# A change to a kernel

A Trainium2 kernel in Tile. Each change is traced through the code before it is run; then its result is given, and at the end why.

## The inputs

From the reference program:

~~~python
D_MODEL = 1024
BATCH = 1
SEQ = 1024
DEPTH = 1
D_RNN = D_MODEL
RNN_BLOCKS = 8
RNN_BLOCK_W = D_RNN // RNN_BLOCKS
CONV_RNN = 4
RG_LRU_C = 8.0
DIFF_HEADS = 4
DIFF_HEAD_DIM = 64
DIFF_QK = DIFF_HEADS * 2 * DIFF_HEAD_DIM
DIFF_WIDTH = DIFF_HEADS * 2 * DIFF_HEAD_DIM
FOX_HEADS = 8
FOX_HEAD_DIM = 64
FOX_WIDTH = FOX_HEADS * FOX_HEAD_DIM
N_BUCKETS = 32
MAX_EXACT = N_BUCKETS // 2
MAX_DISTANCE = 128
Q_BLOCK = 128
D_FF = ((8 * D_MODEL // 3 + 127) // 128) * 128
CONV_FFN = 3
N_BRANCH = 3
EPS = 1e-6
IN_WIDTHS = (D_RNN, D_RNN, DIFF_QK, DIFF_QK, DIFF_WIDTH, FOX_WIDTH, FOX_WIDTH, FOX_WIDTH, FOX_HEADS, N_BRANCH * D_MODEL)
N_IN = int(sum(IN_WIDTHS))
IN_SPLITS = tuple(int(v) for v in np.cumsum(IN_WIDTHS)[:-1])
MIX_WIDTH = 2 * D_MODEL
SSD_WIDTH = MIX_WIDTH // 2
SSD_HEAD_DIM = 64
SSD_HEADS = SSD_WIDTH // SSD_HEAD_DIM
SSD_GROUPS = 2
SSD_HEADS_PER_GROUP = SSD_HEADS // SSD_GROUPS
SSD_STATE = 128
SSD_CONV = 4
SSD_CHUNK = 128
HGRN_WIDTH = MIX_WIDTH // 4
def setup_inputs(seed=0):
    out = dict(first_inputs(seed))
    for name, value in second_inputs(seed + 1).items():
        if name != "x":
            out[name + "_2"] = value
    return out
def setup_inputs(seed=0):
    import zlib
    import numpy as np
    out = dict(_drawn_inputs(seed))
    spreads = {}
    factors = {'rg_b_r': 64.0,
     'rg_b_i': 55.795,
     'diff_lq1': 8.0,
     'diff_subln_g': 4.408,
     'gate_b': 8.0,
     'norm2_g': 4.648,
     'ffn_conv_b': 4.464,
     'ssd_d_2': 2.671}
    for name, (base, spread) in spreads.items():
        noise = np.random.default_rng([zlib.crc32(name.encode()), seed]).standard_normal(out[name].shape)
        drawn = base * np.exp(spread * noise) if base else spread * noise
        out[name] = __import__('jax').numpy.asarray(drawn.astype(out[name].dtype))
    for name, factor in factors.items():
        out[name] = (out[name] * factor).astype(out[name].dtype)
    return out
~~~

## The kernel

This version passes the check below. Parts that the changes do not touch are left out, as marked.

~~~python
import math
from contextlib import ExitStack, contextmanager
from itertools import chain, islice
import numpy as np
import concourse.bass as bass
import concourse.tile as tile
from concourse import mybir
F32 = mybir.dt.float32
F32R = mybir.dt.float32r
I32 = mybir.dt.int32
AF = mybir.ActivationFunctionType
ALU = mybir.AluOpType
AX = mybir.AxisListType
PSUM = bass.MemoryType.PSUM
DRAM = bass.MemoryType.DRAM
P = 128
T = 1024
NT = 8
D = 1024
# ... lines 20 to 31 left out
        return math.trunc(v / q) * q
    a = cut(math.pi / 2, 11)
    b = cut(math.pi / 2 - a, 11)
    return a, b, math.pi / 2 - a - b
def constants():
    i = np.arange(P)
    oh = np.zeros((32, T), np.float32)
    for n in range(T):
        oh[bucket(T - 1 - n), n] = 1.0
    mk = np.zeros((7, P, P), np.int32)
    for lv in range(7):
        b = 64 >> lv
        mk[lv] = (i[:, None] // (2 * b) == i[None, :] // (2 * b)) & (i[:, None] % (2 * b) < b) & (i[None, :] % (2 * b) >= b)
    eye = np.eye(P, dtype=np.float32)
    return {
        "ident": eye,
        "onehot": oh,
        "flip": np.ascontiguousarray(eye[::-1]),
        "cmask": np.where(i[:, None] >= i[None, :], 0.0, 1e30).astype(np.float32),
        "hmask": mk,
        "triu": np.where(i[:, None] <= i[None, :], 0.0, -3e38).astype(np.float32),
    }
class K:
    def __init__(s, tc, I, C, ctx):
        s.tc, s.nc, s.I, s.C, s.ctx = tc, tc.nc, I, C, ctx
        pool = lambda name, bufs, **k: ctx.enter_context(tc.tile_pool(name=name, bufs=bufs, **k))
        s.cst = pool("cst", 1)
        s.small = pool("small", 4)
# ... lines 60 to 84 stand in the diff
        for c in main:
            owed += c * ratio
            while owed > 0:
                got = next(fill, None)
                if got is None:
                    break
                owed -= got
        for _ in fill:
            pass
    def consts(s):
        nc = s.nc
        s.ident = s.cst.tile([P, P], F32, name="ident")
        s.mh = s.cst.tile([P, 1], F32, name="mh")
        nc.gpsimd.memset(s.mh, -0.5)
        s.one = s.cst.tile([P, 1], F32, name="one")
        nc.gpsimd.memset(s.one, 1.0)
    VEC = [
        ("rnn_conv_w", 32), ("rnn_conv_b", 8), ("rg_b_r", 8), ("rg_b_i", 8), ("rg_a", 8),
        ("gate_b", 24), ("diff_subln_g", 1),
        ("ffn_conv_w", 132), ("ffn_conv_b", 44),
        ("ssd_conv_w_2", 48), ("ssd_conv_b_2", 12), ("ssd_norm_w_2", 8), ("hgrn_norm_w_2", 4),
        ("s5_norm_w_2", 4), ("hgrn_lower_bounds_2", 4), ("s5_glu_b_2", 8), ("s5_d_2", 4),
    ]
    def vectors(s, vp):
        nc = s.nc
        rows = sum(r for _, r in s.VEC)
        nb = (rows + P - 1) // P
        s.cv = s.cst.tile([P, nb * P], F32, name="cv")
        s.col = {}
        raw = vp.tile([P, nb, P], F32, name="vraw")
        nc.gpsimd.memset(raw, 0.0)
        at = 0
# ... lines 117 to 128 left out
        for b in range(nb):
            t = s.tt()
# ... lines 131 to 136 left out
        raw = s.wp.tile(shape, F32, name=s.nm("wr"), tag="wr", bufs=s.NW[0])
        s.nc.sync.dma_start(out=raw, in_=src)
        return raw
    def wload(s, src, shape, raw=None):
        raw = raw or s.wraw(src, shape)
        hi = s.wp.tile(shape, F32R, name=s.nm("wh"), tag="wh", bufs=s.NW[1])
        lo = s.wp.tile(shape, F32R, name=s.nm("wl"), tag="wl", bufs=s.NW[2])
        return s.split(raw, hi, lo, s.weng)
    NW = (3, 4, 4)
    def wc(s, src, c0, n=P, raw=None):
        return s.wload(src[:, :, c0 : c0 + n], [P, src.shape[1], n], raw)
# ... lines 148 to 162 left out
        ps = ps[:, half * 512 : half * 512 + 512]
# ... lines 164 to 168 left out
    def proj_c(s, ps, w, H, m=P):
# ... lines 170 to 181 left out
    def proj_cy(s, ps, w, H, m=P):
# ... lines 183 to 186 left out
            for f, h, l in ((slice(0, 512), H[0], H[2]), (slice(512, 1024), H[1], H[3])):
                s.mm(ps[:m, f], a, h[:, k, :], k == 0, False)
                s.mm(ps[:m, f], a, l[:, k, :], False, False)
                s.mm(ps[:m, f], b, h[:, k, :], False, k == nk - 1)
            if k % 2:
                yield 2.6
    def proj_t(s, ps, w, H, t):
        h, l = (H[0], H[2]) if t < 4 else (H[1], H[3])
        c = (t % 4) * P
        for i, (k, whi, wlo) in enumerate(w):
            st, sp = i == 0, i == len(w) - 1
            a, b = h[:, k, c : c + P], l[:, k, c : c + P]
            s.mm(ps, a, whi, st, False)
            s.mm(ps, a, wlo, False, False)
            s.mm(ps, b, whi, False, sp)
    def slot(s, b=False, shape=(P, 8, 512)):
        return (s.hb if b else s.hp).tile(list(shape), F32R, name=s.nm("H"), tag="H")
    def newH(s):
        return [s.slot() for _ in range(4)]
    def rstd(s, ss, n, cols=1):
        nc = s.nc
        v = s.small.tile([P, cols], F32, name=s.nm("var"), tag=f"var{cols}")
        r = s.small.tile([P, cols], F32, name=s.nm("rstd"), tag=f"rstd{cols}")
        nc.gpsimd.tensor_scalar(out=v, in0=ss, scalar1=1.0 / n, scalar2=EPS, op0=ALU.mult, op1=ALU.add)
        for c in range(cols):
            nc.gpsimd.tensor_tensor(out=r[:, c : c + 1], in0=v[:, c : c + 1], in1=s.mh, op=ALU.pow)
        return r
    def to_H(s, xn, H, t, new=None):
# ... lines 215 to 221 stand in the diff
            for k in range(n):
                nc.tensor.transpose(ps[:, k * P : (k + 1) * P], xn[:, (k0 + k) * P : (k0 + k + 1) * P], s.ident)
            ps = ps.rearrange("p (k c) -> p k c", c=P)
            o = hi[:, k0 : k0 + n, c : c + P]
            nc.scalar.activation(o, ps, AF.Copy)
            nc.vector.tensor_tensor(out=lo[:, k0 : k0 + n, c : c + P], in0=ps, in1=o.bitcast(F32), op=ALU.subtract)
    def bcast(s, pool, src, n, name, bufs=1):
        t = pool.tile([P, n], F32, name=s.nm(name), tag=name, bufs=bufs)
        s.nc.sync.dma_start(out=t, in_=src.partition_broadcast(P))
        return t
    def norm(s, xt, G, pool, tag="xn", bufs=2):
        nc = s.nc
        xn = pool.tile([P, D], F32, name=s.nm("xn"), tag=tag, bufs=bufs)
        ss = s.sm("ssq")
        nc.scalar.activation(xn, xt, AF.Square, accum_out=ss)
        r = s.rstd(ss, D)
        nc.vector.scalar_tensor_tensor(out=xn, in0=xt, scalar=r, in1=G, op0=ALU.mult, op1=ALU.mult)
        return xn
    def stage_h1(s, p, bias):
        nc = s.nc
        w_in = s.I["w_in"][0].rearrange("(k p) c -> p k c", p=P)
        H = s.newH()
        G = None
        s.pre = []
        for t in range(NT):
            xt = p.tile([P, D], F32, name=s.nm("x"), tag="x", bufs=4)
            nc.sync.dma_start(out=xt, in_=s.I["x"][0, t * P : (t + 1) * P, :])
            if t == 0:
# ... lines 250 to 259 stand in the diff
            s.proj_h(ps, w, H, 1)
        return H
    def gates(s, p, H, out):
        nc = s.nc
        w_in = s.I["w_in"][0].rearrange("(k p) c -> p k c", p=P)
        gb = s.cst.tile([P, 24], F32, name="gbh")
        nc.vector.tensor_scalar(out=gb, in0=s.cv[:, s.col["gate_b"] : s.col["gate_b"] + 24], scalar1=0.5, scalar2=None, op0=ALU.mult)
        for j in range(24):
            w = s.wc(w_in, 5128 + j * P)
            ps = s.pp()
            yield from s.proj_cy(ps, w, H)
            g = p.tile([P, T], F32, name=s.nm("g"), tag="g", bufs=2)
            nc.scalar.activation(g, ps, AF.Tanh, bias=gb[:, j : j + 1], scale=0.5)
            nc.sync.dma_start(out=out[j], in_=g)
            yield 0.0
    def rnn(s, p, H, out, gates):
        nc = s.nc
        w_in = s.I["w_in"][0].rearrange("(k p) c -> p k c", p=P)
        v = lambda n: p.tile([P, 8], F32, name=n, bufs=1)
        av = s.cv[:, s.col["rg_a"] : s.col["rg_a"] + 8]
        sp = s.softplus(av, -1.0, lambda: p.tile([P, 8], F32, name=s.nm("sp"), tag=s.nm("sp")))
        nsp8, sp8 = v("nsp8"), v("sp8")
        nc.vector.tensor_scalar(out=sp8, in0=sp, scalar1=8.0, scalar2=None, op0=ALU.mult)
        nc.vector.tensor_scalar(out=nsp8, in0=sp, scalar1=-8.0, scalar2=None, op0=ALU.mult)
        gw = []
        for n in ("rg_w_r", "rg_w_i"):
            raw = p.tile([P, 8, P], F32, name=n + "raw", tag="a2", bufs=1)
            nc.sync.dma_start(out=raw, in_=s.I[n][0].rearrange("n c d -> c n d"))
            gw.append(s.split(raw, p.tile([P, 8, P], F32R, name=n + "h", bufs=1), p.tile([P, 8, P], F32R, name=n + "l", bufs=1)))
        big = lambda n, b, dt=F32: p.tile([P, T], dt, name=s.nm(n), tag=n, bufs=b)
        def conv(j):
            if j < 2:
                ps = s.pre[j][0]
            else:
                ps = s.pp()
                s.proj_c(ps, s.wc(w_in, j * P), H)
# ... lines 296 to 302 left out
        def ri(j, x):
            res = []
            for (wh, wl), bias in zip(gw, ("rg_b_r", "rg_b_i")):
                ps = s.pp()
# ... lines 307 to 328 left out
        def gate(j, r, h):
            ps = s.pp()
            s.proj_c(ps, s.wc(w_in, 1024 + j * P), H)
# ... lines 332 to 335 left out
        for g in range(5):
# ... lines 337 to 342 left out
            if g == 0:
                for _ in islice(gates, 5):
                    pass
# ... lines 346 to 374 left out
    def lam_and_bias(s, p, TBd):
# ... lines 376 to 382 left out
        for hf in range(2):
            t = s.tt()
# ... lines 385 to 391 left out
        for h in range(4):
# ... lines 393 to 396 left out
            for hf in range(2):
                t = s.tt()
# ... lines 399 to 414 left out
    def qk(s, p, w, H, scale, tag, res):
        nc = s.nc
        ps = s.pp()
# ... lines 418 to 421 left out
        for c, (r, o) in enumerate((halves, halves[::-1])):
            if l is not None:
                nc.scalar.activation(h[o, c, :], ps[r], AF.Copy, scale=scale)
            nc.scalar.activation(h[r, c, :], ps[r], AF.Copy, scale=scale)
            nc.vector.scalar_tensor_tensor(out=h[o, c, :] if l is None else l[r], in0=ps[r], scalar=scale, in1=h[r, c, :].bitcast(F32), op0=ALU.mult, op1=ALU.subtract)
        res.append((h, l))
    def att_proj(s, p, H, u, R):
        w_in = s.I["w_in"][0].rearrange("(k p) c -> p k c", p=P)
        base, i = (2048, u) if u < 4 else (3584, u - 4)
        res = []
        yield from s.qk(p, s.wc(w_in, base + i * P), H, -0.125, "q", res)
        yield from s.qk(p, s.wc(w_in, base + 512 + i * P), H, 1.0, "k", res)
        q, k = res
        if u % 2 == 0:
            s.V = [p.tile([P, NT, P], F32, name=s.nm("v"), tag="v", bufs=3) for _ in range(2)]
            w = s.wt(w_in, base + 1024 + i * P)
            for t in range(0, NT, 2):
                ps = s.pp()
# ... lines 440 to 455 left out
    def transpose_row(s, pt, w, nk):
        nc = s.nc
        for b0 in range(0, nk // P, 4):
            nb = min(4, nk // P - b0)
            t = s.tt()
            for b in range(nb):
                nc.tensor.transpose(t[:, b * P : b * P + P], w[:, (b0 + b) * P : (b0 + b + 1) * P], s.ident)
            t3 = t.rearrange("p (b c) -> p b c", c=P)
            if b0 == 0:
                nc.scalar.activation(pt[:, b0 : b0 + nb, :], t3[:, :nb, :], AF.Copy)
            else:
                nc.vector.tensor_copy(pt[:, b0 : b0 + nb, :], t3[:, :nb, :])
    def sm(s, n):
        return s.small.tile([P, 1], F32, name=s.nm(n), tag=n)
    def diff_steps(s, p, R, u, tb, nlam, g8, out):
        nc = s.nc
        q, k, v = R[u]
        def first(i, res):
            nk = (i + 1) * P
            E, S = [], []
            for c in range(2):
                ps = s.ss()
# ... lines 478 to 491 left out
        def second(i, e, r0, res):
# ... lines 493 to 495 left out
            o = s.tt()
            for b in range(i + 1):
                nc.tensor.matmul(out=o[:, :P], lhsT=pt[:, b, :], rhs=v[:, b, :], start=b == 0, stop=b == i)
            ob = p.tile([P, P], F32, name=s.nm("ob"), tag="ob", bufs=2)
            ssq = s.sm("ssqo")
            nc.scalar.activation(ob, o[:, :P], AF.Square, scale=r0, accum_out=ssq)
            rs = s.rstd(ssq, P)
            nc.vector.tensor_scalar(out=ob, in0=o[:, :P], scalar1=r0, scalar2=rs, op0=ALU.mult, op1=ALU.mult)
            res += [i, ob]
            yield 0.22 * (i + 1)
        def third(i, ob):
            t = s.tt()
            nc.tensor.transpose(t[:, :P], ob, s.ident)
# ... lines 509 to 528 left out
    def fox_forget(s, p, gp, H, out):
        nc = s.nc
        w_in = s.I["w_in"][0].rearrange("(k p) c -> p k c", p=P)
        ps = s.pp()
        s.proj_c(ps, s.wc(w_in, 5120, 8), H, 8)
# ... lines 534 to 539 left out
        rows = d.rearrange("h (c t) -> (h c) t", t=P)
        nc.sync.dma_start(out=d, in_=z)
        parts = wide()[:64].rearrange("p (n t) -> p n t", t=P)
        at = iter(range(NT))
        take = lambda: parts[:, next(at), :]
        x = take()
        nc.sync.dma_start(out=x, in_=rows)
# ... lines 547 to 553 left out
    def fox_steps(s, p, R, u, mask, csum, out):
# ... lines 555 to 557 left out
        for a in range(2):
            nb = p.tile([P, T], F32, name=s.nm("nb"), tag="nb", bufs=2)
            nc.sync.dma_start(out=nb, in_=csum[(u - 4) * 2 + a].partition_broadcast(P))
            nc.vector.tensor_scalar(out=nb, in0=nb, scalar1=-1.0, scalar2=None, op0=ALU.mult)
            NB.append(nb)
        def first(i, out):
            nk = (i + 1) * P
            res = []
            for a in range(2):
                ps = s.ss()
# ... lines 568 to 580 left out
            out += [i, res]
        def second(i, res, out):
            ob = p.tile([P, P], F32, name=s.nm("ob"), tag="ob", bufs=2)
            pts = []
            for e, _ in res:
                pt = p.tile([P, NT, P], F32, name=s.nm("pt"), tag="pt", bufs=2)
                s.transpose_row(pt, e, (i + 1) * P)
                pts.append(pt)
                yield 0.11 * (i + 1)
            o = s.tt()
            for a, (pt, (_, r0)) in enumerate(zip(pts, res)):
                oa = o[:, a * 64 : a * 64 + 64]
                for b in range(i + 1):
                    nc.tensor.matmul(out=oa, lhsT=pt[:, b, :], rhs=v[:, b, a * 64 : a * 64 + 64], start=b == 0, stop=b == i)
                nc.vector.tensor_scalar(out=ob[:, a * 64 : a * 64 + 64], in0=oa, scalar1=r0, scalar2=None, op0=ALU.mult)
                yield 0.22 * (i + 1)
            out += [i, ob]
        def third(i, ob):
            t = s.tt()
            nc.tensor.transpose(t[:, :P], ob, s.ident)
            yT = p.tile([P, P], F32, name=s.nm("yT"), tag="yT", bufs=2)
            nc.scalar.activation(yT, t[:, :P], AF.Copy)
            nc.sync.dma_start(out=out[:, i * P : i * P + P], in_=yT)
        yield from s.stages(first, second, third)
    def stage_branches(s, YR, YD, YF, G, MR, TBd):
        nc = s.nc
        GATES = (4, 3, 4, 2, 4, 3, 3, 0)
        with ExitStack() as x:
# ... lines 609 to 615 stand in the diff
                    s.vectors(vp)
                    for _ in bias:
                        pass
                gates = s.gates(gp, H, G)
# ... lines 620 to 626 stand in the diff
                g8 = c1.tile([P, 1], F32, name="g8")
                nc.vector.tensor_scalar(out=g8, in0=s.vec("diff_subln_g"), scalar1=1.0 - (0.8 - 0.6 * math.exp(0.0)), scalar2=None, op0=ALU.mult)
                p = x.enter_context(s.tc.tile_pool(name="att", bufs=1))
                s.pend = [None, None]
                R = {}
                for _ in s.att_proj(p, H, 0, R):
                    pass
                for u in range(8):
                    if u < 4:
                        tb = p.tile([P, T], F32, name=s.nm("tb"), tag="nb", bufs=2)
                        nc.sync.dma_start(out=tb, in_=TBd[u])
                        main = s.diff_steps(p, R, u, tb, s.nlam, g8, YD[u])
                    else:
                        main = s.fox_steps(p, R, u, mask, csum, YF[u - 4])
                    if u == 7:
                        main = chain(main, s.behind(), s.behind())
                    def fill():
                        if u == 1:
                            yield s.fox_forget(p, gp, H, csum)
                        if u < 7:
                            yield from s.att_proj(p, H, u + 1, R)
                        yield from islice(gates, 5 * GATES[u])
                        if u == 7:
                            yield from s.merge_rnn(gp, G, YR, YD, MR)
                    n = 10.4 * (GATES[u] + (2 if u < 7 else 8) + (2 if u in (1, 3, 5) else 0) + (1 if u == 1 else 0))
                    s.weave(main, fill(), n / (24.0 if u < 4 else 36.0))
    def merge_rnn(s, p, G, YR, YD, MR):
        nc = s.nc
# ... lines 655 to 662 left out
        for d in range(NT):
            w = s.wc(src, d * P)
            g = big()
            nc.sync.dma_start(out=g, in_=G[d])
            ps = s.pp()
# ... lines 668 to 671 left out
    def load_Y(s, p, Y, bufs):
        y4 = [s.slot(False, (P, 2, 4, 512)) for _ in range(2)]
# ... lines 674 to 680 left out
    def merge(s, p, m, G, MR, Yt, YF, M):
        nc = s.nc
        nk = 4
        for b, wn in enumerate(("w_br_diff", "w_br_fox"), 1):
# ... lines 685 to 689 left out
            for d in range(NT):
                w = s.wc(src, d * P)
                g = p.tile([P, T], F32, name=s.nm("gl"), tag="g", bufs=3)
                nc.sync.dma_start(out=g, in_=G[b * 8 + d])
                if b == 1:
                    nc.sync.dma_start(out=m[:, d, :], in_=MR[d])
                ps = s.pp()
# ... lines 697 to 705 left out
    def wout(s, p, M, x2, H):
# ... lines 707 to 711 left out
        for c in range(2):
            w = s.wt(src, c * 256)
            for t in range(0, NT, 4):
                ps = s.pp().rearrange("p (t c) -> p t c", c=256)
# ... lines 716 to 721 left out
        xn = None
        late = []
        for t in range(NT):
            if t < NT:
                ps = s.pp()
# ... lines 727 to 729 left out
            if t:
                if t % 4 == 1:
                    H[t // 4], H[2 + t // 4] = (s.slot() for _ in range(2))
                if t < NT - 1:
                    s.to_H(xn, H, t - 1)
            if t < NT - 2:
                xn = s.norm(x2[:, t, :], G2, p, "g", 3)
            else:
                late.append(s.norm(x2[:, t, :], G2, s.wp, "wr", s.NW[0]))
# ... lines 739 to 742 left out
    def defer(s, H, late):
        def rest(new):
            for t, xn in enumerate(late, NT - len(late)):
                s.to_H(xn, H, t, new)
        s.rest = rest
    def stage_ffn(s, H, x2, x3, H3out=True):
# ... lines 749 to 752 left out
        with ExitStack() as x:
            p = x.enter_context(s.tc.tile_pool(name="ff", bufs=2))
# ... lines 755 to 757 left out
            def ups(g):
                act = s.slot(True, (P, 2, 2, T))
                for j in range(2):
                    f = 2 * g + j
                    U = []
                    for off in (0, NF):
                        ps = s.pp()
                        if f == off:
                            w = s.wc(up, 0, P, s.raw)
                            s.proj_h(ps, w, H, 0)
                            s.rest(s.ss)
                            s.proj_h(ps, w, H, 1)
                        else:
                            s.proj_c(ps, s.wc(up, (off + f) * P), H)
# ... lines 772 to 782 left out
            def downs(gs, acts):
# ... lines 784 to 787 left out
                rows, late = [], []
                for t in range(NT):
                    ps = s.ss()
                    tk = slice(t * P, t * P + P)
                    for j in range(n1 + 1):
                        if last and t > 1 and j == 2:
                            if t % 4 == 2:
                                H3[t // 4], H3[2 + t // 4] = (s.slot() for _ in range(2))
                            s.to_H(rows[t - 2], H3, t - 2)
# ... lines 797 to 805 left out
                    if last:
                        xf = s.norm(x2[:, t, :], Gf, p, "u", 4)
                        nc.sync.dma_start(out=x3[t], in_=xf)
                        if t < NT - 2:
                            rows.append(s.norm(xf, Gp, p, "u", 4))
                        else:
                            late.append(s.norm(xf, Gp, s.wp, "wr", s.NW[0]))
# ... lines 813 to 836 left out
    def ts(s, out, a, s1, op0, s2=None, op1=None):
        if op1 is None:
# ... lines 839 to 925 left out
    def s5_prep(s, p):
        nc = s.nc
        I = s.I
        new = lambda n, sh, tag=None: p.tile([P] + sh, F32, name="p_" + n, tag="p_" + (tag or n))
# ... lines 930 to 932 left out
        lr, li = new("lr", [16]), new("li", [16])
        for i, o in enumerate((lr, li)):
            t = s.pp()
# ... lines 936 to 938 left out
        step = new("step", [16])
# ... lines 940 to 942 left out
        br, bi = new("br", [16, 16], "W0"), new("bi", [16, 16], "W1")
        for o, n in ((br, "s5_b_re_2"), (bi, "s5_b_im_2")):
            nc.sync.dma_start(out=o, in_=I[n][0].rearrange("(q g) p h -> (g p) q h", g=2))
        cr, nci = new("cr", [16, 16]), new("nci", [16, 16])
        craw = new("craw", [4, 2, 64], "st")
        for o, n, sign in ((cr, "s5_c_re_2", 1.0), (nci, "s5_c_im_2", -1.0)):
# ... lines 949 to 951 left out
            t = s.pp()
# ... lines 953 to 959 left out
        mag, ang = new("mag", [16]), new("ang", [16])
# ... lines 961 to 965 left out
        PR, PI_ = new("PR", [16, 9]), new("PI", [16, 9])
        tm = new("tm", [16, 9])
# ... lines 968 to 978 left out
        f1, f2 = new("f1", [16]), new("f2", [16])
        for i in range(9):
            a, b = (new(n, [16], t) for n, t in zip((f"ph{i}", f"pi{i}"), (("nr", "den"), ("t1", "cor"), (None, None))[min(i, 2)]))
# ... lines 982 to 989 left out
        TB = [[new(f"T{k}{j}", [16, n]) for j in range(2)] for k, n in enumerate((16, 8))]
# ... lines 991 to 998 left out
        nr, den, cor, coi, t1 = (new(n, [16]) for n in ("nr", "den", "cor", "coi", "t1"))
# ... lines 1000 to 1014 left out
        bbr, bbi = new("bbr", [16, 16]), new("bbi", [16, 16])
        tb = new("tb", [16, 16], "tw")
        bq = lambda X: X.unsqueeze(2).to_broadcast([P, 16, 16])
        s.cmul(bbr, bbi, bq(cor), bq(coi), br, bi, tb)
        zero = new("zero", [7 * 16], "tw")
# ... lines 1020 to 1023 left out
        def products(part):
# ... lines 1025 to 1031 left out
            CA = [p.tile([P, 2, 9, 16], F32, name=s.nm("p_CA"), tag=f"p_CA{j}") for j in range(2)]
# ... lines 1033 to 1042 left out
        W, CA = products(0)
        yield 0.3
        for part in range(8):
# ... lines 1046 to 1049 left out
            t = s.pp()
# ... lines 1051 to 1056 left out
            t = s.pp()
# ... lines 1058 to 1063 left out
            TC = [p.tile([P, 2, 8, 16], F32, name=s.nm("p_TC"), tag=f"p_W{j}") for j in range(2)]
# ... lines 1065 to 1074 left out
            if part < 7:
                W, CA = products(part + 1)
            yield 0.3
            yield 0.3
    def s5_core(s, p, H, YH, YL):
        nc = s.nc
        w_in = s.I["w_in_2"][0].rearrange("(k p) c -> p k c", p=P)
# ... lines 1082 to 1084 left out
        def front(i):
            ps = s.pp()
            w = s.wc(w_in, 4624 + i * P, P, s.raw if i == 0 else None)
# ... lines 1088 to 1102 left out
        def core(i, UT):
            G, CA, TC = four("G", [2, 4, P], "GK", 2), four("CA", [2, 4, P], "CA"), four("TC", [2, 4, P], "TC")
            for o, d in ((G, s.s5G), (CA, s.s5CA), (TC, s.s5T)):
                nc.sync.dma_start(out=o, in_=d[i])
            xx = [s.tt(), s.tt()]
            for q in range(4):
                for g2 in range(2):
                    r = slice(g2 * 64, g2 * 64 + 64)
                    for j in range(2):
                        nc.tensor.matmul(out=xx[j][r, q * P : q * P + P], lhsT=G[:, j, q, r], rhs=UT[:, 2 * q + g2, :], start=True, stop=True)
# ... lines 1113 to 1135 left out
        def back(i, UT, KI, CA, S):
            ysb = four("ysb", [8, P], "a", 3)
            for g2 in range(2):
                t = s.tt()
# ... lines 1140 to 1171 left out
    def s5_gate(s, H, gate):
        w_in = s.I["w_in_2"][0].rearrange("(k p) c -> p k c", p=P)
        for c in range(2):
            w = s.wt(w_in, 5136 + c * 256)
            for t in range(0, NT, 2):
                ps = s.tt().rearrange("p (t c) -> p t c", c=256)
# ... lines 1178 to 1181 left out
    def s5_glu(s, p, gate, YH, YL, MIX):
        nc = s.nc
        I = s.I
# ... lines 1185 to 1188 left out
        for t in range(NT):
            ps = s.pp()
# ... lines 1191 to 1202 left out
            ss = s.sm("ssq")
            nc.scalar.activation(v[:, 512:], v[:, :512], AF.Square, accum_out=ss)
            r = s.rstd(ss, 512)
            nc.vector.scalar_tensor_tensor(out=v[:, :512], in0=v[:, :512], scalar=r, in1=W5, op0=ALU.mult, op1=ALU.mult)
            nc.sync.dma_start(out=MIX[t][:, 1536:2048], in_=v[:, :512])
    def stage_hgrn(s, H, MIX):
        nc = s.nc
        I = s.I
        w_in = I["w_in_2"][0].rearrange("(k p) c -> p k c", p=P)
        with ExitStack() as x:
            c1 = x.enter_context(s.tc.tile_pool(name="hgc", bufs=1))
            p = x.enter_context(s.tc.tile_pool(name="hg", bufs=1))
# ... lines 1215 to 1229 left out
            def front(hd):
                ps = s.pp()
                s.proj_c(ps, s.wc(w_in, 2576 + hd * P), H)
# ... lines 1233 to 1235 left out
                ps = s.pp()
                s.proj_c(ps, s.wc(w_in, 3088 + hd * P), H)
# ... lines 1238 to 1246 left out
            def values(hp):
                out = []
                for c0, func in ((3600, AF.Copy), (4112, AF.Silu)):
                    w = s.wt(w_in, c0 + hp * 256)
                    dst = p.tile([P, NT, 256], F32, name=s.nm("vg"), tag=f"vg{c0}", bufs=s.nvg)
                    for t in range(NT):
                        ps = s.pp()
# ... lines 1254 to 1259 left out
            def levels(hd):
# ... lines 1261 to 1263 left out
                for c in range(0, NT, 4):
                    t = s.tt()
# ... lines 1266 to 1270 left out
                for lv in range(7):
# ... lines 1272 to 1281 left out
                    for c in range(0, NT, 4):
                        t = s.tt()
# ... lines 1284 to 1288 left out
            def across(hd):
                q, k, cum, A = QK.pop(hd)
# ... lines 1291 to 1301 left out
                for c in range(0, NT, 4):
                    t = s.tt()
# ... lines 1304 to 1307 left out
                ob = p.tile([P, NT, P], F32, name=s.nm("ob"), tag="ob")
                S = None
                for c in range(NT):
                    vc = V[:, c, :]
                    o = s.tt()
# ... lines 1313 to 1315 left out
                    if c < NT - 1:
                        st = s.tt()
# ... lines 1318 to 1324 left out
                    ss = s.sm("ssq")
                    nc.scalar.activation(ob[:, c, :], o[:, :P], AF.Square, accum_out=ss)
                    r = s.rstd(ss, P)
                    nc.vector.scalar_tensor_tensor(out=ob[:, c, :], in0=o[:, :P], scalar=r, in1=GS[:, c, :], op0=ALU.mult, op1=ALU.mult)
                    yield 0.8
                nc.sync.dma_start(out=MIX[:, :, 1024 + hd * P : 1024 + hd * P + P].rearrange("t p d -> p t d"), in_=ob)
            s.nvg = 1
            for _ in front(0):
                pass
            z = s.ssd_z(p, H, s.z_d)
            for _ in islice(z, 6):
                pass
            s.weave(levels(0), values(0), 42.0 / 16)
            s.weave(across(0), front(1), 21.0 / 7)
            s.weave(levels(1), chain(front(2), s.ssd_dt(p, H, s.CL, s.CD, s.ac_d)), 31.0 / 16)
            s.weave(across(1), islice(z, 6), 15.0 / 7)
            s.weave(levels(2), values(1), 42.0 / 16)
            s.weave(across(2), front(3), 21.0 / 7)
            s.weave(levels(3), islice(z, 8), 21.0 / 16)
            s.weave(across(3), z, 12.0 / 7)
    def ssd_z(s, p, H, z_d):
        w_in = s.I["w_in_2"][0].rearrange("(k p) c -> p k c", p=P)
        for c in range(4):
            w = s.wt(w_in, c * 256)
            for t in range(NT):
                ps = s.pp()
# ... lines 1351 to 1353 left out
                s.nc.sync.dma_start(out=z_d[t][:, c * 256 : c * 256 + 256], in_=zt)
                yield 2.6
    def ssd_xbc(s, p, H, xs_d, bc_d, bt_d):
        nc = s.nc
        w_in = s.I["w_in_2"][0].rearrange("(k p) c -> p k c", p=P)
        for j in range(12):
            ps = s.pp()
            w = s.wc(w_in, 1024 + j * P)
# ... lines 1362 to 1369 left out
            if j >= 8:
                nc.sync.dma_start(out=bc_d[:, :, j - 8, :].rearrange("c p t -> p c t"), in_=xc.rearrange("p (c t) -> p c t", t=P))
            if j < 10:
                xt = p.tile([P, NT, P], F32, name=s.nm("sxt"), tag="sxt", bufs=2)
                for c in range(0, NT, 4):
                    t = s.tt()
                    for q in range(4):
                        nc.tensor.transpose(t[:, q * P : q * P + P], xc[:, (c + q) * P : (c + q + 1) * P], s.ident)
                    nc.scalar.activation(xt[:, c : c + 4, :], t.rearrange("p (a b) -> p a b", b=P), AF.Copy)
                o = xs_d[:, :, j * P : j * P + P] if j < 8 else bt_d[:, :, (j - 8) * P : (j - 7) * P]
                nc.sync.dma_start(out=o.rearrange("t p d -> p t d"), in_=xt)
            yield 11.0
    def ssd_dt(s, p, H, CL, CD, ac_d):
        nc = s.nc
        w_in = s.I["w_in_2"][0].rearrange("(k p) c -> p k c", p=P)
        new = lambda n, sh: p.tile(sh, F32, name="dt_" + n)
        ps = s.pp()
        s.proj_c(ps, s.wc(w_in, 2560, 16), H, 16)
        z16 = new("z16", [16, T])
# ... lines 1389 to 1391 left out
        z = new("z", [P, P])
        nc.sync.dma_start(out=z, in_=zd)
        col = new("col", [16, 2])
        nc.sync.dma_start(out=col[:, 0:1], in_=s.I["ssd_dt_bias_2"].rearrange("o h -> h o"))
        nc.sync.dma_start(out=col[:, 1:2], in_=s.I["ssd_a_log_2"].rearrange("o h -> h o"))
        rep = new("rep", [16, 16, NT])
        nc.vector.tensor_copy(rep, s.ident[:16, :16].unsqueeze(2).to_broadcast([16, 16, NT]))
        t = s.tt()
        nc.tensor.matmul(out=t[:, :2], lhsT=rep.rearrange("p h c -> p (h c)"), rhs=col, start=True, stop=True)
        ba = new("ba", [P, 2])
        nc.vector.tensor_copy(ba, t[:, :2])
        a = new("a", [P, 1])
# ... lines 1404 to 1406 left out
        dt = s.softplus(z, 1.0, lambda: new(s.nm("sp"), [P, P]))
        ac, de, ea = new("ac", [P, P]), new("de", [P, P]), new("ea", [P, P])
        s.ts(de, dt, a, ALU.mult)
        nc.vector.tensor_tensor_scan(ac, s.one.to_broadcast([P, P]), de, 0.0, ALU.mult, ALU.add)
        nc.sync.dma_start(out=ac_d, in_=ac)
# ... lines 1412 to 1414 left out
        t = s.tt()
        for i, X in enumerate((dt, ac, de, ea)):
            nc.tensor.transpose(t[:, i * P : i * P + P], X, s.ident)
        nc.vector.tensor_copy(CL.rearrange("p i c -> p (i c)"), t)
        nc.vector.tensor_copy(z, ea[:, P - 1 : P].to_broadcast([P, P]))
        t = s.tt()
        nc.tensor.matmul(out=t[:, :P], lhsT=z, rhs=s.ident, start=True, stop=True)
        nc.vector.tensor_copy(CD, t[:, :P])
        yield 8.0
    def ssd_chunks(s, p, CL, CD, ac_d, xs_d, z_d, bc_d, bt_d, MIX):
        nc = s.nc
        I = s.I
        big = lambda n, b: p.tile([P, 1024], F32, name=s.nm(n), tag=n, bufs=b)
        hc = lambda X: X.rearrange("p (h c) -> p h c", c=NT)
        col = lambda i, c, n: hc(CL[:, i, :])[:, :, c].unsqueeze(2).to_broadcast([P, 16, n])
        h3 = lambda X, n: X.rearrange("p (h n) -> p h n", n=n)
        cs = {}
        def load(c):
            BC = p.tile([P, 4, P], F32, name=s.nm("sBC"), tag="sBC", bufs=2)
            nc.sync.dma_start(out=BC, in_=bc_d[c])
            M = p.tile([P, 16, P], F32, name=s.nm("sM"), tag="sM", bufs=2)
            nc.sync.dma_start(out=M, in_=ac_d.rearrange("(h c) t -> c h t", c=NT)[c].partition_broadcast(P))
            xs, zt = big("sxs", 2), big("szt", 2)
            nc.sync.dma_start(out=xs, in_=xs_d[c])
            Bt = p.tile([P, 256], F32, name=s.nm("sBt"), tag="sBt", bufs=2)
            nc.sync.dma_start(out=Bt, in_=bt_d[c])
            nc.sync.dma_start(out=zt, in_=z_d[c])
            return M, BC, xs, Bt, zt
        def bc(BC):
            t = s.tt()
# ... lines 1445 to 1449 left out
        def prep(c, SC, M, BC, xs, Bt, zt):
            for h in range(16):
                nc.vector.scalar_tensor_tensor(out=M[:, h, :], in0=M[:, h, :], scalar=hc(CL[:, 1, :])[:, h, c : c + 1], in1=tri, op0=ALU.add, op1=ALU.min)
# ... lines 1453 to 1463 left out
        d16 = s.bcast(p, I["ssd_d_2"][0], 16, "sd")
# ... lines 1465 to 1469 left out
        for c in range(NT):
# ... lines 1471 to 1473 left out
            yd = s.ss()
# ... lines 1475 to 1481 left out
            if c:
                yo = s.ss()
# ... lines 1484 to 1492 left out
            if c < NT - 1:
                st = s.ss()
# ... lines 1495 to 1499 left out
                else:
                    nc.gpsimd.tensor_tensor(out=h3(H2, 64), in0=h3(Hs, 64), in1=hc(CD)[:, :, c].unsqueeze(2).to_broadcast([P, 16, 64]), op=ALU.mult)
# ... lines 1502 to 1505 left out
            ss = s.small.tile([P, 2], F32, name=s.nm("ssq2"), tag="ssq2")
            for g in range(2):
                nc.scalar.activation(zt[:, g * 512 : g * 512 + 512], y[:, g * 512 : g * 512 + 512], AF.Square, accum_out=ss[:, g : g + 1])
            r = s.rstd(ss, 512, 2)
# ... lines 1510 to 1512 left out
            nc.sync.dma_start(out=MIX[c][:, 0:1024], in_=y)
            s.ssd_done = c + 1
            yield 0.0
    def mix_rows(s, p, MIX, k0, ts, Mx):
        for t in ts:
            assert k0 or t < s.ssd_done
            row = p.tile([P, D], F32, name=s.nm("mrow"), tag="mrow", bufs=2)
            s.nc.sync.dma_start(out=row, in_=MIX[t][:, k0 * P : k0 * P + D])
            if t % 4 == 0:
                Mx[t // 4], Mx[2 + t // 4] = (s.slot() for _ in range(2))
            s.to_H(row, Mx, t)
            yield 0.9
    def out_part(s, p, MIX, acc_d, Mx2):
        src = s.I["w_out_2"][0].rearrange("(k p) c -> p k c", p=P)
        Mx = [None] * 4
        for c in range(4):
            w = s.wt(src[:, 8:16, :], c * 256)
            for t in range(0, NT, 2):
                if c == 0:
                    yield from s.mix_rows(p, MIX, 8, (t, t + 1), Mx)
                if c == 3 and t >= 4:
                    yield from s.mix_rows(p, MIX, 0, (t - 4, t - 3), Mx2)
                ps = s.tt().rearrange("p (t c) -> p t c", c=256)
                for q in range(2):
                    s.proj_t(ps[:, q, :], w, Mx, t + q)
                o = p.tile([P, 2, 256], F32, name=s.nm("ao"), tag="ao", bufs=2)
                s.nc.scalar.activation(o, ps, AF.Copy)
                s.nc.sync.dma_start(out=acc_d[t : t + 2, :, c * 256 : c * 256 + 256].rearrange("t p c -> p t c"), in_=o)
                yield 5.2
        yield from s.mix_rows(p, MIX, 0, range(4, 7), Mx2)
    def stage_out(s, p, MIX, acc_d, x3, out, Mx):
        nc = s.nc
        src = s.I["w_out_2"][0].rearrange("(k p) c -> p k c", p=P)
        acc = p.tile([P, NT, D], F32, name="oacc", bufs=1)
        def first(c, w, ts):
            for t in ts:
                ps = s.tt().rearrange("p (t c) -> p t c", c=256)
                for q in range(2):
                    s.proj_t(ps[:, q, :], w, Mx, t + q)
                o = acc[:, t : t + 2, c * 256 : c * 256 + 256]
                s.add(o, ps, o)
        w = [s.wt(src[:, 0:8, :], c * 256) for c in (0, 1)]
        for t in range(NT):
            nc.sync.dma_start(out=acc[:, t, :], in_=acc_d[t])
        Gp = s.bcast(p, s.I["post_norm_w_2"][0], D, "gpost")
        for ts in ((0, 2), (4,), (6,)):
            for c in range(2):
                first(c, w[c], ts)
            if ts[0] == 0:
                for _ in s.mix_rows(p, MIX, 0, (7,), Mx):
                    pass
        w = [s.wt(src[:, 0:8, :], c * 256) for c in (2, 3)]
        for t in range(NT):
            xt = p.tile([P, D], F32, name=s.nm("x3"), tag="x3", bufs=2)
            nc.sync.dma_start(out=xt, in_=x3[t])
            ps = s.tt()
            for c in range(2):
                s.proj_t(ps[:, c * 256 : c * 256 + 256], w[c], Mx, t)
            s.add(acc[:, t, 512:], ps, acc[:, t, 512:])
            y = p.tile([P, D], F32, name=s.nm("oy"), tag="oy", bufs=2)
            ss = s.sm("ssq")
            nc.scalar.activation(y, acc[:, t, :], AF.Square, accum_out=ss)
            r = s.rstd(ss, D)
            nc.vector.scalar_tensor_tensor(out=y, in0=acc[:, t, :], scalar=r, in1=Gp, op0=ALU.mult, op1=ALU.mult)
            s.add(y, y, xt)
            nc.sync.dma_start(out=out[t], in_=y)
    def block1(s, X3):
        YR = s.scratch("yr_d", [8, P, T])
        YD = s.scratch("yd_d", [4, P, T])
        YF = s.scratch("yf_d", [4, P, T])
        G = s.scratch("g_d", [24, P, T])
        MR = s.scratch("mr_d", [8, P, T])
        TBd = s.scratch("tb_d", [4, P, T])
        pool = lambda n, b=1: s.tc.tile_pool(name=n, bufs=b)
        s.stage_branches(YR, YD, YF, G, MR, TBd)
# ... lines 1588 to 1600 stand in the diff
        xs_d = s.scratch("xs_d", [NT, P, 1024])
        s.z_d = s.scratch("z_d", [NT, P, 1024])
        bc_d = s.scratch("bc_d", [NT, P, 4, P])
        bt_d = s.scratch("bt_d", [NT, P, 256])
# ... lines 1605 to 1611 stand in the diff
                    with pool("s5") as p:
                        core = s.s5_core(p, H, YH, YL)
                        with pool("sx") as px:
                            xbc = s.ssd_xbc(px, H, xs_d, bc_d, bt_d)
                            next(core)
                            s.rest(s.tt)
                            s.weave(islice(core, 13), xbc, 132.0 / 142)
                        pg = late.enter_context(s.tc.tile_pool(name="s5gt", bufs=1, side="right"))
                        gate = pg.tile([P, NT, 512], F32, name="s5gate")
                        s.weave(core, s.s5_gate(H, gate), 42.0 / 40)
                    with pool("s5g") as p:
                        s.s5_glu(p, gate, YH, YL, MIX)
# ... lines 1624 to 1639 stand in the diff
        s.s5_scratch()
        H = s.block1(X3)
        s.block2(H, X3, out)
NAMES = """x norm1_g w_in rnn_conv_w rnn_conv_b rg_w_r rg_b_r rg_w_i rg_b_i rg_a diff_lq1 diff_lk1 diff_lq2 diff_lk2
diff_subln_g rel_bias fox_b_f gate_b w_br_rnn w_br_diff w_br_fox w_out norm2_g ffn_up ffn_conv_w ffn_conv_b ffn_down
final_g pre_norm_w_2 post_norm_w_2 w_in_2 w_out_2 ssd_conv_w_2 ssd_conv_b_2 ssd_dt_bias_2 ssd_a_log_2 ssd_d_2
ssd_norm_w_2 hgrn_lower_bounds_2 hgrn_norm_w_2 s5_lambda_re_2 s5_lambda_im_2 s5_log_step_2 s5_b_re_2 s5_b_im_2
s5_c_re_2 s5_c_im_2 s5_d_2 s5_glu_w_2 s5_glu_b_2 s5_norm_w_2""".split()
def kernel(**inputs):
    import concourse.bacc as bacc
    from concourse.bass_utils import run_bass_kernel_spmd
    nc = bacc.Bacc("TRN2", target_bir_lowering=False, num_devices=1)
    arrays, I, C = {}, {}, {}
    for group, src in ((I, {n: inputs[n] for n in NAMES}), (C, constants())):
        for name, a in src.items():
            a = np.ascontiguousarray(a)
            full = ("in_" if group is I else "const_") + name
            arrays[full] = a
            group[name] = nc.dram_tensor(full, a.shape, mybir.dt.from_np(a.dtype), kind="ExternalInput").ap()
    out = nc.dram_tensor("out_0_dram", (1, T, D), F32, kind="ExternalOutput").ap()
    with tile.TileContext(nc) as tc:
        with ExitStack() as ctx:
            K(tc, I, C, ctx).run(out[0].rearrange("(t p) d -> t p d", p=P))
    r = run_bass_kernel_spmd(nc, [arrays], core_ids=[0])
    return r.results[0]["out_0_dram"]
~~~

## The check

Each version is built for the chip and then run in the instruction-level simulator with its race detector on. The run must end, and the outputs must be finite and agree with the reference within bounds. A version can fail by a data race, a semaphore race, a deadlock, NaN or inf, wrong values, a read of memory that it has not written, or a refusal by the build. The simulator fills memory that was never written with NaN and refuses most reads of bytes that still belong to an earlier tile. Tile gives a tile its slot at its first write; tiles of one tag take their slots in the order in which the code first writes them, while other ready work may be reordered; a deadlock over slots is found when the kernel is built.

## Change 1, to the kernel above

~~~diff
--- before.py
+++ after.py
@@ -60,25 +60,37 @@
         s.wp = pool("wp", 4)
         s.hp = pool("hp", 4)
         s.dram = pool("dram", 1, space=DRAM)
-        s.n = 0
-        s.weng = None
+        s.lower = pool("lower", 1, space=PSUM)
+        s.n = s.npp = 0
+        s.weng = s.single = None
+        s.rows = s.pp
     def nm(s, base):
         s.n += 1
         return f"{base}_{s.n}"
     def scratch(s, name, shape):
         return s.dram.tile(shape, F32, name=name, tag=name)
     @contextmanager
-    def banks(s, pp, ss, tt):
-        assert 2 * pp + 2 * ss + tt <= 8
-        s.nb = {"pp": pp, "ss": ss, "tt": tt}
-        with s.tc.tile_pool(name=s.nm("psum"), bufs=1, space=PSUM) as s.psum:
+    def banks(s, ss, tt):
+        assert 2 * ss + tt <= 4
+        with s.tc.tile_pool(name=s.nm("psum"), bufs=1, space=PSUM) as s.upper:
+            s.nss, s.ntt, s.lend = ss, tt, 0
             yield
+    def pair(s, pool, tag, n):
+        return pool.tile([P, 1024], F32, name=s.nm(tag), tag=tag, bufs=n)
     def pp(s):
-        return s.psum.tile([P, 1024], F32, name=s.nm("pp"), tag="pp", bufs=s.nb["pp"])
+        s.npp += 1
+        return s.pair(s.lower, "pp", 2) if s.npp % (2 + s.lend) < 2 else s.ss()
     def ss(s):
-        return s.psum.tile([P, 1024], F32, name=s.nm("ss"), tag="ss", bufs=s.nb["ss"])
+        return s.pair(s.upper, "ss", s.nss) if s.nss else s.pair(s.lower, "pp", 2)
     def tt(s):
-        return s.psum.tile([P, 512], F32, name=s.nm("tt"), tag="tt", bufs=s.nb["tt"])
+        if s.single is not None:
+            if not s.single:
+                ps = [s.pp(), s.pp()]
+                s.single = [None] * 4 + [p[:, h * 512 : h * 512 + 512] for p in ps for h in range(2)]
+            t = s.single.pop(0)
+            if t is not None:
+                return t
+        return s.upper.tile([P, 512], F32, name=s.nm("tt"), tag="tt", bufs=s.ntt)
     @staticmethod
     def weave(main, fill, ratio):
         owed = 0.0
@@ -215,7 +227,7 @@
         nc = s.nc
         hi, lo = (H[0], H[2]) if t < 4 else (H[1], H[3])
         c = (t % 4) * P
-        new = new or (s.pp if s.nb["pp"] else s.tt)
+        new = new or s.rows
         n = 4 if new == s.tt else 8
         for k0 in range(0, 8, n):
             ps = new()
@@ -250,10 +262,10 @@
                 nc.sync.dma_start(out=s.ident, in_=s.C["ident"])
                 G = s.bcast(p, s.I["norm1_g"][0], D, "g1")
             if t == 4:
-                s.pre = [(s.pp(), s.wc(w_in, j * P)) for j in range(2)]
+                s.pre = [(s.pair(s.lower, "pp", 2), s.wc(w_in, j * P)) for j in range(2)]
             if t in (4, 5):
                 s.proj_h(*s.pre[t - 4], H, 0)
-            s.to_H(s.norm(xt, G, p, "xn", 4), H, t, s.tt if t > 4 and t % 2 else s.pp)
+            s.to_H(s.norm(xt, G, p, "xn", 4), H, t, s.pp if t < 4 else s.tt if t > 4 and t % 2 else s.ss)
             if t in (1, 3):
                 next(bias, None)
         for ps, w in s.pre:
@@ -609,7 +621,8 @@
             gp = x.enter_context(s.tc.tile_pool(name="gt", bufs=2))
             csum = s.scratch("csum", [8, T])
             pool = lambda n, b=1: s.tc.tile_pool(name=n, bufs=b)
-            with s.banks(3, 0, 2):
+            with s.banks(1, 2):
+                s.lend = 1
                 with pool("h1", 2) as p, pool("vecs") as vp, pool("lamb") as lp:
                     bias = s.lam_and_bias(lp, TBd)
                     H = s.stage_h1(p, bias)
@@ -620,7 +633,7 @@
                 with pool("rnn") as p:
                     for _ in s.rnn(p, H, YR, gates):
                         pass
-            with s.banks(2, 1, 2):
+                s.lend = 0
                 c1 = x.enter_context(s.tc.tile_pool(name="attc", bufs=1))
                 mask = c1.tile([P, P], F32, name="cmask")
                 nc.sync.dma_start(out=mask, in_=s.C["cmask"])
@@ -1588,13 +1601,14 @@
         with ExitStack() as x:
             s.hb = x.enter_context(pool("hb", 2))
             acc = x.enter_context(pool("x2p", 1)).tile([P, NT, T], F32, name="acc")
-            with s.banks(4, 0, 0):
+            with s.banks(2, 0):
+                s.lend = 2
                 M, H = [None] * 4, [None] * 4
                 with pool("s5p", 1) as sp, pool("mg", 1) as p:
                     s.weng = s.nc.gpsimd
                     s.weave(chain(s.merge(p, acc, G, MR, s.Yd, YF, M), s.wout(p, M, acc, H)), s.s5_prep(sp), 11 / 125.0)
-            s.weng = None
-            with s.banks(2, 2, 0):
+                s.weng = None
+                s.lend = 0
                 return s.stage_ffn(H, acc, X3)
     def block2(s, H, X3, out):
         MIX = s.scratch("mix_d", [NT, P, 2 * D])
@@ -1605,7 +1619,7 @@
         s.ac_d = s.scratch("ac_d", [P, P])
         acc_d = s.scratch("acc_d", [NT, P, D])
         pool = lambda n: s.tc.tile_pool(name=n, bufs=1)
-        with s.banks(2, 0, 4):
+        with s.banks(0, 4):
             with pool("s5y") as yp:
                 YH, YL = (yp.tile([P, 4, T], F32R, name=n) for n in ("s5yh", "s5yl"))
                 with ExitStack() as late:
@@ -1624,16 +1638,18 @@
             c1 = s.ctx.enter_context(pool("sdc"))
             s.CL, s.CD = c1.tile([P, 4, P], F32, name="sCL"), c1.tile([P, P], F32, name="sCD")
             s.stage_hgrn(H, MIX)
-        Mx = [None] * 4
-        with s.banks(0, 2, 4), pool("ob") as po:
-            with pool("sd") as p:
-                ssd = s.ssd_chunks(p, s.CL, s.CD, s.ac_d, xs_d, s.z_d, bc_d, bt_d, MIX)
-                fill = s.out_part(po, MIX, acc_d, Mx)
-                for _ in islice(fill, 6):
-                    pass
-                s.weave(ssd, fill, 84.0 / 59)
-        with s.banks(0, 0, 8), pool("ot") as p:
-            s.stage_out(p, MIX, acc_d, X3, out, Mx)
+            Mx = [None] * 4
+            s.rows = s.tt
+            with pool("ob") as po:
+                with pool("sd") as p:
+                    ssd = s.ssd_chunks(p, s.CL, s.CD, s.ac_d, xs_d, s.z_d, bc_d, bt_d, MIX)
+                    fill = s.out_part(po, MIX, acc_d, Mx)
+                    for _ in islice(fill, 6):
+                        pass
+                    s.weave(ssd, fill, 84.0 / 59)
+            s.single = []
+            with pool("ot") as p:
+                s.stage_out(p, MIX, acc_d, X3, out, Mx)
     def run(s, out):
         X3 = s.scratch("x3_d", [NT, P, D])
         s.consts()
~~~

### Trace

1. The hunks in order.
 - `__init__`: PSUM pool `lower`; new `npp`, `single`, `rows`.
 - `banks(ss, tt)`: pool `upper`, at most 4 banks. `pp`, `ss` and `tt` choose between `lower` tag "pp" (2 slots of 2 banks) and `upper`.
 - `to_H`: default allocator `s.rows`.
 - `stage_h1`: `pre` taken directly from `lower`; tokens 4 to 7 go to `ss` or `tt`.
 - `stage_branches`: one `banks(1, 2)`, with `lend` 1 and then 0.
 - `block1`: one `banks(2, 0)`, with `lend` 2 and then 0.
 - `block2`: `banks(0, 4)` to the end; `rows = s.tt`, then `single = []`.

2. PSUM space. A [P, 1024] fp32 tile is 4096 bytes per partition, 2 banks, so `lower` is 2 × 2 = 4 banks. `banks(1, 2)` is 2 + 2 = 4, `banks(2, 0)` is 4, `banks(0, 4)` is 4. Each total is 8 banks, which is what the Trainium skill's PSUM page gives. `lower` is opened on `ctx` before any `upper`, so the nesting is ordered.

3. `pp` arithmetic. With `lend` 0, `npp % 2 < 2` always holds and the tile is `lower`. With `lend` 1, one in three goes to `ss()`, where `nss` is 1. With `lend` 2, two in four go to `ss()`, where `nss` is 2. Can `ss()` ask for a tag with no slots? With `nss` 0 it returns the lower pair, so no.

4. `stage_h1` by hand.
 - t = 0: npp 1, 1 % 3 = 1, lower.
 - t = 1: npp 2, `ss`.
 - t = 2: npp 3, lower. t = 3: npp 4, lower.
 - t = 4: `pre` makes two lower tiles without counting. `s.proj_h(*s.pre[0], H, 0)` writes the first, then `to_H` uses `ss`.
 - t = 5: `pre[1]` is written, then `to_H` uses `tt` twice with n = 4.
 - t = 6: `ss`. t = 7: `tt`.
 From here both lower slots are held until `conv(0)` and `conv(1)`. Does anything before those need a lower tile? The `to_H` calls at t ≥ 4 avoid `pp`. The printed part of `vectors` uses `s.tt()`, and so do the printed allocations of `lam_and_bias`. The gates generator is only created. The closing `proj_h(ps, w, H, 1)` writes tiles that already have slots. No cycle appears.

5. `rnn`. `conv(j)` for j < 2 takes `s.pre[j][0]`. A later lower request needs one of the two slots back. `conv(0)` reads `pre[0]` after its second half is projected, which depends on H alone. Even if `pre[1]` stays unread for a while, one lower slot rotates, and `pre[1]`'s read depends on no later tile. `islice(gates, 5)` covers one whole j: `proj_cy` yields at k = 1, 3, 5, 7, then `yield 0.0`. No gate tile is left half projected. The order in `for g in range(5)` is partly left out; the printed lines show no holder of both slots that waits on a third.

6. Attention. After `s.lend = 0` the configuration is 2 pp, 1 ss, 2 tt. The former `banks(2, 1, 2)` gave the same counts, and here the slots carry over instead of being reopened. Tile orders slot reuse by the releases of the earlier tiles, so the removed pool boundary takes away no needed wait. `c1` and `att` enter `x` inside the `with`, on the SBUF side.

7. `merge`, `wout` and `s5_prep` woven. Four buffers of one tag become 2 + 2 with rotation. Can one generator hold a tile across a yield and starve the other? Each printed use takes one `pp` at a time. With one tile held, the other slot of its tag still rotates, and the holder's finish does not depend on the other generator's later tile. The consumer lines are left out, so that is as far as the printed lines show.

8. `stage_ffn`. `lend` becomes 0 before it, while `nss` stays 2: two `lower` pp and two `ss`. `s.rest(s.ss)` runs between the halves of the first `ps`. `to_H` passes `s.ss`, which is not equal to `s.tt`, so n = 8 over 1024 columns fits. `downs` calls `to_H` with the default `s.rows`, bound to `s.pp`: also n = 8. `weng = None` is still set before the FFN.

9. `block2`, first part. `nss` 0 and `ntt` 4, with `pp` always lower: 2 pairs and 4 singles. `s.single` is None, so `tt` goes straight to `upper`. During `ssd_chunks`, `yd`, `yo` and `st` come from `ss()`, which now gives the lower pair: two buffers. `out_part`'s rows go through `s.rows = s.tt`, set before that generator starts. `new == s.tt` compares bound methods of one object and is true, so n = 4 over 512 columns is right. Had `rows` stayed `pp`, the rows would compete with `ss`, but the line `s.rows = s.tt` closes that.

10. `stage_out` with `single`. Call 1 finds an empty list, makes two pairs and sets `[None] * 4` plus four halves. Calls 1 to 4 pop None and take upper tiles. Call 5 is `ps[0][:, 0:512]`, call 6 `ps[0][:, 512:1024]`, calls 7 and 8 the same of `ps[1]`. Call 9 starts again. Each half is exactly one bank, so a `start=True` in one half cannot clear the other's written bits: the skill's PSUM page puts the zero region at the 2 KiB bank containing the output.

11. Does a half behave as an operand? `s.tt().rearrange("p (t c) -> p t c", c=256)` now also acts on a slice, 512 = 2 × 256. `to_H` slices and rearranges it as 4 × 128. `proj_t` into columns 0:256 and then 256:512 of one bank finishes the first group before the second starts, so nothing is accumulated after the clear.

12. Slot order for the pairs. `ps[0]` of round 2 is first written at call 13 and needs a round 1 pair released, meaning both halves evacuated. The halves of calls 5 to 8 are read by `s.add` or `to_H`, which depend on nothing from call 13 on. Program order of first writes is ps[0], then ps[1]. No cycle.

13. Count of calls: ts (0, 2) gives 4, row 7 gives 2, (4,) gives 2, (6,) gives 2, the tail gives 8, in all 18. Calls 17 and 18 open a third round, whose two pairs are made by `pp()` and never written or read. A slot is given at first write, so these claim none and block nothing. Whether the builder objects to an unused tile is not shown; there is no read of them that could fail.

14. Row 7: `t % 4` is 3, so no new `Mx` slots. `(6,)` reads tokens 6 and 7 after `mix_rows(... (7,) ...)`, and (4,) reads 4 and 5. `out_part` ended at `range(4, 7)`. The sequence is intact.

15. Weighing. No certain fault was met. The riskiest new access is the lower-pair request after `pre` has taken both lower slots; the line `s.pp if t < 4 else s.tt if t > 4 and t % 2 else s.ss` closes it up to the convolutions, which then free the slots. Smaller risks are the left-out `rnn` lines and the two unused pairs. The forecast is a pass.

Verdict before the run: it passes the check (chance of passing: 84 in 100).

### Result

The version passed the check.

## Why change 1 passed

A near version deadlocked:

~~~text
DeadlockException: Deadlock detected!
Tile ss_75_369 (needed by I-370, InstMatmult from kernel.py::235) is waiting for a slot of tag 'ss' of pool 'psum_1' (bufs=1); all of that tag's slots are held by ss_50_254.
Tile wh_126_724 (needed by I-726, InstActivation from kernel.py::167) is waiting for a slot of tag 'wh' of pool 'wp' (bufs=4); all of that tag's slots are held by wh_105_563, wh_119_660, wh_52_257, wh_56_264.
Tile wr_152_958 (needed by I-959, InstDMACopy from kernel.py::150) is waiting for a slot of tag 'wr' of pool 'wp' (bufs=3); all of that tag's slots are held by wr_125_722, wr_136_804, wr_140_862.
[cut]
~~~

From that version to this one:

~~~diff
--- before.py
+++ after.py
@@ -263,8 +263,8 @@
                 G = s.bcast(p, s.I["norm1_g"][0], D, "g1")
             if t == 4:
-                s.pre = [(s.pp(), s.wc(w_in, j * P)) for j in range(2)]
+                s.pre = [(s.pair(s.lower, "pp", 2), s.wc(w_in, j * P)) for j in range(2)]
             if t in (4, 5):
                 s.proj_h(*s.pre[t - 4], H, 0)
-            s.to_H(s.norm(xt, G, p, "xn", 4), H, t, s.tt if t > 4 and t % 2 else s.pp)
+            s.to_H(s.norm(xt, G, p, "xn", 4), H, t, s.pp if t < 4 else s.tt if t > 4 and t % 2 else s.ss)
             if t in (1, 3):
                 next(bias, None)
~~~

The tightest place is `stage_h1`. Each `pre` tile stays held until `s.proj_h(ps, w, H, 1)`, which reads tokens 4 to 7 of `H`, and its later reader in `conv`. So no `to_H` of those tokens may need a slot that a `pre` tile occupies. The version keeps this with `s.pair(s.lower, "pp", 2)`, which puts both `pre` tiles in the two lower slots, and with `... else s.ss`, which sends tokens 4 and 6 to the free upper pair, while 5 and 7 use `tt`.

The near version called `s.pp()` with `lend` 1. Counts 1 to 4 serve tokens 0 to 3; count 5 gives 5 % 3 = 2, so `pre[0]` takes the only `ss` slot. Count 6 (`pre[1]`) and count 7 (token 4) are lower. Count 8 (token 6) gives 2 again and asks for `ss`. Its transpose waits for `pre[0]`, whose second half waits for token 6.

The message shows `ss_75_369` waiting on `ss_50_254` with bufs=1; these are likely token 6 and `pre[0]`. The `wh` and `wr` waits are likely consequences. The slot rule comes from the code and the message. Previously `banks(3, 0, 2)` left a third `pp` slot rotating.

On a chip. No chip run of this version is shown, and a pass in the simulator leaves that open.

The trace in hindsight. The forecast was right. Step 4 decided it: both `pre` tiles lower, tokens 4 and 6 on `ss`, 5 and 7 on `tt`; step 15 names the same risk and line. It did not spell out that counted calls would put `pre[0]` on the single `ss` slot. Recounted: 8 banks in each configuration, 18 `tt` calls in `stage_out`, round 2 halves from call 13. Steps 5 and 7 rested partly on left-out lines of `rnn` and `merge`; the pass settles those for the build and simulator. It also settles step 13's doubt: the two unused pairs are accepted.

To carry over. When a shared PSUM tag is split into pools chosen by a running counter, count the calls by hand and check that no tile held across later work takes the slot which that work must have before the tile can be finished.
